# Two-layer mixed sequence model: sparse attention, mLSTM, RG-LRU, RWKV and feed-forward

A Trainium2 kernel in Tile, and a series of changes to it. Each change is traced through the code, then its result is given.

The kernel keeps the residual stream for 512 tokens and 1024 features in SBUF, with a copy in DRAM while a mixing block uses its tiles, and runs two kinds of mixing block and feed-forward block over it. Linear layers stream weight units, split each fp32 operand into a high and a low part, and accumulate three products per slice of the contraction in a PSUM bank before an evacuation function reads it. The stages are Python generators that `together` steps in turn, so matrix work is traced between the vector and scalar steps of attention, mLSTM, RG-LRU and the RWKV recurrence. The RWKV part works on eight chunks of 64 tokens: `prep` builds scaled operands for four head pairs, `invert` and `ready` prepare the triangular inverses, and `chain` carries the states. Tiles come from tagged pools with a fixed number of slots, and semaphores follow from the traced reads and writes.

## The inputs

The reference program's inputs, by name, type and shape:

~~~text
x: float32 [1, 512, 1024]
positions: int32 [1, 512]
norm_mix: float32 [2, 1024]
w_in: float32 [2, 1024, 8272]
mlstm_conv_w: float32 [2, 4, 1024]
mlstm_conv_b: float32 [2, 1024]
mlstm_i_bias: float32 [2, 4]
mlstm_f_bias: float32 [2, 4]
mlstm_norm: float32 [2, 512]
rglru_conv_w: float32 [2, 4, 512]
rglru_conv_b: float32 [2, 512]
rglru_w_a: float32 [2, 8, 64, 64]
rglru_b_a: float32 [2, 512]
rglru_w_x: float32 [2, 8, 64, 64]
rglru_b_x: float32 [2, 512]
rglru_lambda: float32 [2, 512]
w_branch: float32 [2, 3, 512, 1024]
w_out: float32 [2, 1024, 1024]
norm_ffn: float32 [2, 1024]
ffn_up: float32 [2, 1024, 6144]
ffn_conv_w: float32 [2, 3, 3072]
ffn_conv_b: float32 [2, 3072]
ffn_down: float32 [2, 3072, 1024]
norm_final: float32 [1024]
c_2: float32 [1, 1024]
ada_w_2: float32 [2, 1024, 6144]
ada_b_2: float32 [2, 6144]
norm1_g_2: float32 [2, 1024]
w_in_2: float32 [2, 1024, 4384]
v_down_2: float32 [1, 1024, 32]
mu_shift_2: float32 [2, 1824]
mu_v_2: float32 [1, 32]
w0_2: float32 [2, 512]
w_up_2: float32 [2, 64, 512]
a0_2: float32 [2, 512]
a_up_2: float32 [2, 64, 512]
v0_2: float32 [1, 512]
v_up_2: float32 [1, 32, 512]
g_up_2: float32 [2, 160, 512]
k_k_2: float32 [2, 512]
k_a_2: float32 [2, 512]
r_k_2: float32 [2, 8, 64]
lnx_g_2: float32 [2, 512]
lnx_b_2: float32 [2, 512]
pool_w_2: float32 [2, 4, 128, 128]
pool_scale_2: float32 [2, 512]
proj_a_2: float32 [2, 512, 1024]
proj_b_2: float32 [2, 512, 1024]
w_out_2: float32 [2, 1024, 1024]
norm2_g_2: float32 [2, 1024]
w_gu_2: float32 [2, 1024, 5632]
w_down_2: float32 [2, 2816, 1024]
final_g_2: float32 [1024]
~~~

## The kernel

This version passes the check below. Parts that the changes do not touch are left out, as marked.

~~~python
from contextlib import ExitStack, contextmanager
import ml_dtypes
import numpy as np
import concourse.bass as bass
import concourse.tile as tile
from concourse import mybir
from concourse._compat import with_exitstack
F32 = mybir.dt.float32
BF16 = mybir.dt.bfloat16
F32R = mybir.dt.float32r
I32 = mybir.dt.int32
ACTF = mybir.ActivationFunctionType
ALU = mybir.AluOpType
S = 512
DM = 1024
KD = 8
DEPTH = 2
MB = 4
NH_M = 4
DFF1 = 3072
DFF2 = 2816
UNIT = 1024
EPS_N = 1e-6
EPS_GN = 64e-5
NEG = -1e30
TOPK = 128
RWC = 64
PW = (2, 4, 8, 16)
EXP_HALF = 0.6065306597126334
# ... lines 30 to 61 left out
UNITS = weight_units()
UIDX = {(k, g): i for i, (k, g, _, _) in enumerate(UNITS)}
VEC = {}
# ... lines 65 to 80 left out
NVEC = _vec_plan()
SMALL = {}
# ... lines 83 to 89 left out
NSMALL = _small_plan()
CST = {}
# ... lines 92 to 129 left out
def pack(inp):
    inp = {k: np.asarray(v) for k, v in inp.items()}
    W = {}
# ... lines 133 to 150 left out
    for l in range(DEPTH):
        w = inp["w_in"][l]
        def c1(n):
            return w[:, OFF1[n][0]:OFF1[n][1]]
# ... lines 155 to 202 left out
        mu3[:96] = np.tile(mu[1792:1824], 3)
        s3 = np.tile(s3, 3)
# ... lines 205 to 239 left out
        psm(("gv", l), np.tile(inp["g_up_2"][l][128:], (3, 1)))
# ... lines 241 to 264 left out
def kernel_body(ctx: ExitStack, tc: tile.TileContext, aps: dict, out: bass.AP, taps=None, stop=None,
                           start=None):
    nc = tc.nc
    V, A, G, T = nc.vector, nc.scalar, nc.gpsimd, nc.tensor
    taps = taps or {}
    cp = ctx.enter_context(tc.tile_pool(name="cp", bufs=1))
    wp = ctx.enter_context(tc.tile_pool(name="wp", bufs=2))
    sp = ctx.enter_context(tc.tile_pool(name="sp", bufs=4))
    cur = {n: (ctx.enter_context(tc.tile_pool(name="u" + n, bufs=b)), "u") for n, b in (("h", 16), ("v", 4))}
    dp = ctx.enter_context(tc.tile_pool(name="dp", bufs=1, space=bass.MemoryType.DRAM))
    @contextmanager
    def phase(sb, ps):
        with ExitStack() as e:
            new = {k: (e.enter_context(tc.tile_pool(name="u" + k, bufs=n)), "u") for k, n in sb.items()}
            new.update({k: (e.enter_context(tc.tile_pool(name="p" + k, bufs=n, space=bass.MemoryType.PSUM)), "p")
# ... lines 280 to 285 left out
    def first_of(*tags):
        return next(t for t in tags if t in cur)
    def U(name, tag, shape=(128, 512), dt=F32):
        return cur[tag][0].tile(list(shape), dt, name=name, tag="u" + tag)
    def SM(name, n, bufs=4):
        return sp.tile([128, n], F32, name=name, tag=name, bufs=bufs)
    def MX(name, tag="lin", banks=1):
        return cur[tag][0].tile([128, banks * 512], F32, name=name, tag="p" + tag)
    def tap(name, tiles):
        if name in taps:
            o = taps[name]
            for i, t in enumerate(tiles):
                nc.scalar.dma_start(o[i], t.bitcast(F32) if t.dtype == F32R else t)
# ... lines 299 to 302 left out
    def load_consts(b):
        if b == 0:
            cst[0] = cp.tile([128, NC0], F32, name="cst0")
            A.dma_start(cst[0], aps["c0"])
            return
        t = cp.tile([128, NC2 + NC3 // 2], F32, name=f"cst{b}", tag="cblk")
# ... lines 309 to 314 left out
    vec = cp.tile([128, NVEC], F32, name="vec")
    x2 = [cp.tile([128, 2, S], F32, name=f"x{k}") for k in range(KD // 2)]
    x = [t[:, i] for t in x2 for i in range(2)]
    sums2 = cp.tile([128, 2 * S], F32, name="sums")
    sums = [sums2[:, i * S:i * S + S] for i in range(2)]
    def pair(dram, i, sl):
        return dram[i * 256:i * 256 + 256, sl].rearrange("(k p) s -> p k s", k=2)
# ... lines 322 to 324 left out
    def C(n, lo=0, hi=None):
        k, a, b = CST[n]
        return cst[k][:, a + lo:(b if hi is None else a + hi)]
    def VC(k, l=0):
        a, b = VEC[k, l]
        return vec[:, a:b]
    ident = C("ident")
    parted = []
    def split(src, nm, tag, scale=1.0, ltag=None):
        H = U(nm + "H", tag, dt=F32R)
        L = U(nm + "L", ltag or tag, dt=F32R)
# ... lines 336 to 343 left out
    def wunit(key, g, tag=None, sub=None):
# ... lines 345 to 348 left out
        raw = wp.tile([128, UNIT], F32, name="raw", tag="raw", bufs=3)
        if tag:
            hl = [[U("w" + p, tag, dt=F32R) for _ in range(2)] for p in "hl"]
        else:
            hl = [[wp.tile([128, UNIT // 2], F32R, name="w" + p, tag="w" + p, bufs=5) for _ in range(2)] for p in "hl"]
# ... lines 354 to 362 left out
        def part(k, c):
            o = slice(k % kc * n + c.start, k % kc * n + c.stop)
            return [t[:, o] for t in cut[k // kc]]
        return part
    HALVES = (slice(0, S // 2), slice(S // 2, S))
    ALL = slice(0, S)
# ... lines 369 to 375 left out
    def behind():
        return tc.issue_after(newest[0])
# ... lines 378 to 381 left out
    def run_soon():
        while soon:
            soon.pop(0)()
    def lin_fm(*a, **k):
        for _ in lin_steps(*a, **k):
            pass
    def lin_steps(key, mts, hs, evac, first=0, last=0, tag="lin", fine=0):
        kt = len(hs)
        gm = UNIT // (kt * 128)
        units = {}
        spare = first_of("fm", "f", "e")
        def fetch(m, tag):
            if m // gm not in units:
                units[m // gm] = wunit(key, m // gm, tag, G.tensor_tensor if fine else None)
        def part(m, ps, sl, k):
            wh, wl = units[m // gm](k, slice((m % gm) * 128, (m % gm) * 128 + 128))
            for i, (w_, h_) in enumerate(((wh, hs[k][0]), (wh, hs[k][1]), (wl, hs[k][0]))):
                mm = T.matmul(ps[:, sl], w_, h_[:, sl], start=(k == 0 and i == 0), stop=(k == kt - 1 and i == 2))
            newest[:] = [mm.ins]
            run_later(2 if sl is ALL else 1)
        if first:
            ps = [MX("lnt", t) for t in {"T2": ("T2",) * 3,
                                         "x": ("x", "x", "x", "lin")}[first_of("T2", "x")][:first]]
            for m in range(first):
                fetch(m, spare if m > 1 else None)
                if m and begun:
                    begun.pop()()
            for sl in HALVES:
                for m0 in range(0, first, 2):
                    for k in range(kt):
                        for m in range(m0, min(m0 + 2, first)):
                            part(m, ps[m], sl, k)
                run_later()
            for m in range(first):
                evac(m, ps[m])
                yield True
        for m in range(first, mts - last):
            units = {g: u for g, u in units.items() if g >= m // gm}
            fetch(m, None)
            t = tag if isinstance(tag, str) else tag[m % len(tag)]
            ps = MX("lnt", t, 2)[:, :512] if t == "a2" else MX("lnt", t)
            for k in range(kt):
                part(m, ps, ALL, k)
                if k == 3:
                    run_soon()
                if fine and k % fine == fine - 1 and k < kt - 1:
                    yield False
            evac(m, ps)
            yield True
        for m in range(mts - last, mts):
            fetch(m, spare)
        for sl in HALVES if last else ():
            for m in range(mts - last, mts):
                ps = MX("lnt", tag)
                for k in range(kt):
                    part(m, ps, sl, k)
                evac(m, ps, sl)
                yield True
    def lin_tokens(key, l, hs, evac):
        units = []
        ps = [MX("lnt", t) for t in ("pb", "pb", "lin", "lin")]
        for c in range(4):
            units.append(wunit((key % c, l), 0, "fm" if c > 1 else None, G.tensor_tensor if begun and c < 2 else None))
# ... lines 445 to 458 left out
    def tm_steps(key, hs, evac, first=0, fine=0):
# ... lines 460 to 465 left out
        for t in range(4):
# ... lines 467 to 470 left out
            yield
    def rsqrt(v, n, nm):
        y = SM(nm + "y", n)
        t = SM(nm + "t", n)
        V.tensor_scalar(y.bitcast(I32), v.bitcast(I32), -0.5, float(0x5F3759DF), op0=ALU.mult, op1=ALU.add)
        for _ in range(3):
            V.tensor_mul(t, y, y)
            V.scalar_tensor_tensor(t, t, -0.5, v, op0=ALU.mult, op1=ALU.mult)
            V.scalar_tensor_tensor(y, t, 1.5, y, op0=ALU.add, op1=ALU.mult)
        return y
# ... lines 481 to 491 left out
    def bcast(r, dst, sl):
# ... lines 493 to 495 left out
        R = MX("R", first_of("pb", "ch", "nm"))
# ... lines 497 to 519 left out
    def normed(g, shift=None):
        hs = [(U("hH", "h", dt=F32R), U("hL", "h", dt=F32R)) for _ in range(KD)]
        def half(sl):
            for k in range(KD):
                h = U("hn", "v", (128, 256))
                V.scalar_tensor_tensor(h, x[k][:, sl], g[:, k:k + 1], sums[0][:, sl], op0=ALU.mult, op1=ALU.mult)
                H, L = hs[k][0][:, sl], hs[k][1][:, sl]
# ... lines 527 to 551 left out
        def one():
            later.extend([[D1, lambda: next(st[0])], [D2, spread]])
# ... lines 554 to 557 left out
    def gain_shift(name, l):
# ... lines 559 to 568 left out
        return gn, mods[l][:, 0:8]
    def taps_conv(ps, taps_w, bias, nt, tag="v"):
        y = U("cv", tag)
        A.activation(y, ps, ACTF.Identity, bias=bias, scale=taps_w[nt - 1])
# ... lines 573 to 575 left out
    def both(*gens):
        gens = [iter(g_) for g_ in gens]
        while gens:
# ... lines 579 to 581 left out
            yield
    def together(*gens):
        for _ in both(*gens):
            pass
    def lent(gen, n):
        for _ in range(n):
            if next(gen, gen) is gen:
                return
            yield
    def merge(*a, **k):
        for _ in merge_steps(*a, **k):
            pass
    def merge_steps(key_g, key_b, l, hs, ys, merged, tag, ytag, fine=0, done=None, bank="lin"):
        yhl = [split(y, "y", ytag, sc) for y, sc in ys]
        gt = []
        def evg(m, ps):
            t = U("gt", tag)
            A.activation(t, ps, ACTF.Tanh, scale=0.5)
            gt.append(t)
        def evb(m, ps):
            if merged[m] is None:
                t = U("mg", tag)
                V.scalar_tensor_tensor(t, gt[m], 1.0, ps, op0=ALU.add, op1=ALU.mult)
                merged[m] = t
            else:
                t = U("mt", tag)
                i = V.scalar_tensor_tensor(t, gt[m], 1.0, ps, op0=ALU.add, op1=ALU.mult)
                G.tensor_tensor(merged[m], merged[m], t, op=ALU.add)
                if done and m:
                    with tc.issue_after(i.ins):
                        done(m - 1)
        sg, sb = lin_steps((key_g, l), 8, hs, evg, tag=bank, fine=fine), lin_steps((key_b, l), 8, yhl, evb, tag=bank, fine=fine)
        for _ in range(8):
            for st in sg, sb:
                while not next(st):
                    yield
                yield
    CS = {}
    angles = []
    def rope_tables():
# ... lines 622 to 635 left out
        MAGIC = 12582912.0
# ... lines 637 to 661 left out
    def rope_ev(lst, nm, tag):
        def ev(m, ps):
            q = U("rq", "t")
            A.copy(q, ps)
            o = U("ro", "t")
            rope(q, 128, o, ps)
            lst.append(split(o, nm, tag))
        return ev
    def dsa_mask(j, qi, kid, wcol, masks):
        wd = 128 * (j + 1)
        acc = U("sc", "sc")
        for h in range(8):
            e, p = h % 2, h // 2
            ps = MX("is", "pb")
            qe = qi[p][e]
            for i, t in enumerate(kid):
                T.matmul(ps[:, :wd], qe[:, j * 128:j * 128 + 128], t[:, :wd], start=(i == 0), stop=(i == 1))
            rl = U("rl", "rl")
            A.activation(rl[:, :wd], ps[:, :wd], ACTF.Relu, scale=64 ** -0.5 * 8 ** -0.5)
            w_ = wcol[:, j, 4 + h:5 + h]
            if h == 0:
                V.tensor_scalar(acc[:, :wd], rl[:, :wd], w_, None, op0=ALU.mult)
            else:
                V.scalar_tensor_tensor(acc[:, :wd], rl[:, :wd], w_, acc[:, :wd], op0=ALU.mult, op1=ALU.add)
            yield
        V.tensor_add(acc[:, wd - 128:wd], acc[:, wd - 128:wd], C("dmask"))
        for r in range(TOPK // 8):
            m8 = SM("m8", 8)
            V.max(m8, acc[:, :wd])
            V.match_replace(acc[:, :wd], m8, acc[:, :wd], -3e38)
            yield
        V.tensor_scalar(acc[:, :wd], acc[:, :wd], -2e38, NEG, op0=ALU.is_gt, op1=ALU.mult)
        masks[j] = acc[:, :wd]
    def dsa_attend(j, q, k, v, mk, yc):
        wd = 128 * (j + 1)
        pv = MX("pv", "pv")
# ... lines 698 to 725 left out
        def values(p):
            for i in range(j + 1):
                for h in (2 * p, 2 * p + 1):
                    r = slice(64 * (h % 2), 64 * (h % 2) + 64)
                    T.matmul(pv[r, p * 128:p * 128 + 128], v[i][:, h * 64:h * 64 + 64],
                             pts[h][:, i * 128:i * 128 + 128], start=(i == 0), stop=(i == j))
# ... lines 732 to 744 left out
        for p in range(4):
            A.copy(yc[p][:, j * 128:j * 128 + 128], pv[:, p * 128:p * 128 + 128])
    def dsa(q, k, v, masks, yc):
        for j in range(4):
            while j not in masks:
                yield
            yield from dsa_attend(j, q, k, v, masks[j], yc)
    def mgates(smt, l, out):
        ifb = VC("ifb", l)
        r = slice(64, 68)
        rf = slice(96, 100)
        T1 = sums[0]
        G.memset(T1, 0.0)
        V.tensor_copy(pick[r], ident[r, 64:68])
        af = U("af", "rl")
        A.activation(af[r], smt[rf], ACTF.Abs, bias=ifb[rf], scale=1.0)
        A.activation(af[r], af[r], ACTF.Exp, scale=-1.0)
        yield
        A.activation(af[r], af[r], ACTF.Ln, bias=1.0)
        ls = U("ls", "rl")
        V.tensor_scalar(ls[r], smt[rf], ifb[rf], 0.0, op0=ALU.add, op1=ALU.min)
        yield
        V.tensor_scalar(T1[r], smt[r], ifb[r], None, op0=ALU.add)
        yield
        V.tensor_sub(ls[r], ls[r], af[r])
        yield
        g = af
        V.tensor_tensor_scan(g[r], C("ones")[r, 0:1].to_broadcast([4, S]), ls[r], 0.0, op0=ALU.mult, op1=ALU.add)
        yield
        yield
        m = sums[1]
        V.tensor_tensor_scan(m[r], ls[r], T1[r], 0.0, op0=ALU.add, op1=ALU.max)
        yield
        yield
        V.tensor_sub(ls[r], g[r], m[r])
        V.tensor_sub(T1[r], T1[r], g[r])
        A.activation(T1[rf], m[r], ACTF.Exp, scale=-1.0)
        yield
        Gt = [U("GtH", "t", dt=F32R), U("GtL", "fd", dt=F32R)]
        A.copy(Gt[0][r], ls[r])
        V.tensor_sub(Gt[1][r], ls[r], Gt[0][r].bitcast(F32))
        out.extend([T1, Gt])
        yield
    pick = sp.tile([128, 4], F32R, name="pick", tag="pick", bufs=1)
    def mlstm(T1, Gt, q, k, v, mo, ya):
# ... lines 790 to 796 left out
        for h in range(4):
# ... lines 798 to 805 left out
            P = []
            for i in range(4):
                D = U("D", "t")
# ... lines 809 to 811 left out
                sp_ = MX("sp", "pb")
                T.matmul(sp_[:, i * 128:], k[h][:, i * 128:i * 128 + 128], q[h][:, i * 128:], start=True, stop=True)
                V.scalar_tensor_tensor(D[:, i * 128:], sp_[:, i * 128:], 0.25 * 128 ** -0.5, D[:, i * 128:],
                                       op0=ALU.mult, op1=ALU.mult)
# ... lines 816 to 818 left out
            num = U("num", "sc", (128, 4, 129))
            st = SM("bst", 24, 2).rearrange("p (t c) -> p t c", t=4)
            mv = SM("bmv", 8, 2).rearrange("p (t c) -> p t c", t=4)
            for j in range(4):
                o = MX("o", "pb")
# ... lines 824 to 828 left out
                yield
            dn = SM("dn", 4, 2)
            V.scalar_tensor_tensor(dn, num[:, :, 128], -1.0, num[:, :, 128], op0=ALU.mult, op1=ALU.max)
            V.tensor_tensor(dn, dn, col[:, :, 32 + h], op=ALU.max)
            rd = SM("rd", 4, 2)
            V.reciprocal(rd, dn)
            vv = SM("vv", 4, 2)
            V.tensor_mul(vv, mv[:, :, 1], rd)
            V.tensor_mul(vv, vv, rd)
            V.tensor_scalar(vv, vv, EPS_N, None, op0=ALU.add)
            rs = rsqrt(vv, 4, "mrs")
            V.tensor_mul(rd, rd, rs)
            yield
            def give(h, num, mv, rd):
                for j in range(4):
                    V.tensor_scalar(num[:, j, :128], num[:, j, :128], mv[:, j, 0:1], rd[:, j:j + 1], op0=ALU.subtract,
                                    op1=ALU.mult)
                for _ in range(3):
                    yield
                yt = MX("yt", "pb")
                for j in range(4):
                    T.transpose(yt[:, j * 128:j * 128 + 128], num[:, j, :128], ident)
                V.scalar_tensor_tensor(mo[h], mo[h], 1.0, yt, op0=ALU.add, op1=ALU.mult)
                ya.append(mo[h])
            rest = give(h, num, mv, rd)
        for _ in rest:
            yield
        yield
    def rglru(l, xc, gl):
        for t in gl:
            A.activation(t, t, ACTF.Gelu_apprx_tanh)
        tmp = U("spl", "t")
        spl, t0, hb = tmp[:, 0:4], tmp[:, 4:8], tmp[:, 8:16]
        lam = VC("lam", l)
        A.activation(t0, lam, ACTF.Abs)
        A.activation(t0, t0, ACTF.Exp, scale=-1.0)
        A.activation(t0, t0, ACTF.Ln, bias=1.0)
        V.tensor_scalar(spl, lam, -1.0, 0.0, op0=ALU.mult, op1=ALU.max)
        V.tensor_add(spl, spl, t0)
        V.tensor_scalar(spl, spl, 2.0, None, op0=ALU.mult)
        V.tensor_scalar(hb[:, 0:4], VC("rba", l), 0.5, None, op0=ALU.mult)
        V.tensor_scalar(hb[:, 4:8], VC("rbx", l), 0.5, None, op0=ALU.mult)
        wax = {}
        for nm in ("wa", "wx"):
# ... lines 873 to 897 left out
    def ffn(l, hs, chunks, names, glu, upd, nxt):
# ... lines 899 to 904 left out
        order = sorted(range(len(chunks)), key=lambda c: (c > 0) * chunks[c])
        def gates(c):
            def ev(m, ps):
                gs[c][m] = glu(c, m, ps)
            lin_fm((names[0] % c, l), chunks[c], hs, ev, first=4 if c == order[0] else 0)
# ... lines 910 to 924 left out
    def add1(m, ps, sl=ALL):
        return V.tensor_add(x[m][:, sl], x[m][:, sl], ps[:, sl])
# ... lines 927 to 937 left out
    xd = dp.tile([8, 128, 512], F32, name="xd")
    def mix1(l):
# ... lines 940 to 960 left out
        soon.append(columns)
        kf = U("kf", "t")
        rope(smt, 64, kf)
        kid = []
        qi, q, k = [], [], []
        masks = {0: C("dmask")}
        roped = []
        def ev_qi(m, ps):
# ... lines 969 to 972 left out
            if m:
                with tc.issue_after(i.ins):
                    if m == 1:
                        A.dma_start(kf[64:128], kf[0:64])
                        kid.extend(split(kf, "k", "fd"))
                    heads(m - 1)
        def heads(m):
            o = roped[m]
            qi.append([])
            for e in range(2):
                t = U("qe", "fm", dt=F32R)
                high, low = slice(64 * e, 64 * e + 64), slice(64 - 64 * e, 128 - 64 * e)
                A.copy(t[high], o[high])
                V.tensor_sub(t[low], o[high], t[high].bitcast(F32))
                qi[m].append(t)
        def chosen(pace):
            n = 0
            for _ in range(4):
                yield
            for j in (1, 2, 3):
                for _ in dsa_mask(j, qi, kid, wcol, masks):
                    yield
                    n += 100 - pace[j - 1]
                    while n >= pace[j - 1]:
                        n -= pace[j - 1]
                        yield
        def keys():
            banks = ("lin", "pv", "lin", "a2")
            yield from lin_steps(("aq", l), 4, hs, rope_ev(q, "q", "fm"), tag=banks, fine=1)
            yield from lin_steps(("ak", l), 4, hs, rope_ev(k, "k", "fd"), tag=banks, fine=1)
        lin_fm(("qi", l), 4, hs, ev_qi, tag=("lin", "lin", "pv"))
        heads(3)
        fill = chosen((50, 60, 60))
        together(keys(), lent(fill, 60))
        yc = [U("yc", "fd") for _ in range(4)]
        cw, cb = VC("cw", l), VC("cb", l)
        qk, mv, mo = [], [], []
        def ev_qk(m, ps):
            y = taps_conv(ps, [cw[:, t * 8 + m:t * 8 + m + 1] for t in range(4)], cb[:, m:m + 1], 4)
            s = x[m]
            A.activation(s, y, ACTF.Tanh, scale=0.5)
            V.scalar_tensor_tensor(s, s, 1.0, y, op0=ALU.add, op1=ALU.mult)
            qk.append(s)
# ... lines 1016 to 1020 left out
        def ev_mo(m, ps):
            t = U("mo", "fm")
            A.activation(t, ps, ACTF.Tanh, scale=0.5)
            mo.append(t)
        def beside():
            QK = lin_steps(("qk", l), 8, hs, ev_qk, fine=1)
            MV = tm_steps(("mv", l), hs, ev_mv, fine=1)
            MO = lin_steps(("mo", l), 4, hs, ev_mo, fine=1)
            for g_ in (QK, MV, MO):
                yield from g_
        gated = []
        def gates():
            while 3 not in masks:
                yield
            yield from mgates(smt, l, gated)
        dense = beside()
        for _ in lent(dense, 6):
            pass
        together(dsa(q, k, v, masks, yc), fill, gates(), dense)
        del q, k, v, qi, kid
        tap(f"yc{l}", yc)
        rcw, rcb = VC("rcw", l), VC("rcb", l)
        ya, xc, gl = [], [], []
        def ev_rx(m, ps):
            xc.append(taps_conv(ps, [rcw[:, t * 4 + m:t * 4 + m + 1] for t in range(4)], rcb[:, m:m + 1], 4, "fd"))
        def ev_rg(m, ps):
            gl.append(U("rg", "fd"))
            A.copy(gl[m], ps)
        def beside():
            yield from lin_steps(("rx", l), 4, hs, ev_rx, fine=2)
            yield from lin_steps(("rg", l), 4, hs, ev_rg, fine=2)
            yield from merge_steps("g2", "br2", l, hs, [(y, 1.0) for y in yc], merged, "fd", "fd", 2, None,
                                   ("lin", "pv", "lin", "a2"))
        merged = [None] * 8
        fill = beside()
        together(mlstm(*gated, qk[:4], qk[4:], mv, mo, ya), lent(fill, 42))
        tap(f"ya{l}", ya)
        endstage(f"mix{l}")
        mnh = SM("mnh", 4, 1)
        with tc.issue_after(settled[0]):
            V.tensor_scalar(mnh, VC("mn", l), 0.5, None, op0=ALU.mult)
        together(rglru(l, xc, gl), fill)
        tap(f"yb{l}", gl)
        for i in range(KD // 2):
# ... lines 1065 to 1067 left out
            else:
                nc.sync.dma_start(x2[i], pair(aps["xT"], i, ALL))
        merge("g0", "br0", l, hs, [(y, mnh[:, i:i + 1]) for i, y in enumerate(ya)], merged, "fd", "fd", bank=("lin", "pb"))
        mhl = []
        def halve(m):
            mhl.append(split(merged[m], "m", "fd", 0.5))
        merge("g1", "br1", l, hs, [(y, 1.0) for y in gl], merged, "fd", "fm", 0, halve, ("lin", "pb"))
        halve(7)
        lin_fm(("out", l), 8, mhl, finishing(8, add1, "ffn1", l), last=4)
# ... lines 1077 to 1092 left out
    def final_norm(g):
        def half(sl):
            for k in range(KD):
                A.activation(x[k][:, sl], x[k][:, sl], ACTF.Copy, scale=g[:, k:k + 1])
                E = G if sl is HALVES[0] or k % 3 == 2 else V
# ... lines 1098 to 1101 left out
    mods = [cp.tile([128, 48], F32, name=f"mod{l}") for l in range(DEPTH)]
    gains = [cp.tile([128, 16], F32, name=f"gain{l}") for l in range(DEPTH)]
# ... lines 1104 to 1130 left out
    def small(nm, l, tag):
        t = U("sm_" + nm, tag)
        lo = SMALL[nm, l][0]
        nc.sync.dma_start(t, aps["small"][:, lo:lo + 512])
        return t
    vfd = dp.tile([4, 128, 512], F32, name="vfd")
# ... lines 1137 to 1141 left out
    def mix2(l):
# ... lines 1143 to 1163 left out
        def smalls():
            wsm.update({n: small(n, l, "f") for n in ("wa2", "gv")})
        begun.append(smalls)
        lin_fm(("2s", l), 3, hs, shift_ev(ss, 12, "ss", "f"), first=3)
        A.activation(ss[0][0:64], ss[0][0:64], ACTF.Tanh)
        for i in (1, 2):
            n = 128 if i == 1 else 96
            A.activation(ss[i][:n], ss[i][:n], ACTF.Tanh, scale=0.5)
            V.tensor_scalar(ss[i][:n], ss[i][:n], 0.5, 0.5, op0=ALU.mult, op1=ALU.add)
        rows = {"wup": ("wa2", 0, 64), "aup": ("wa2", 64, 128), "vup": ("gv", 96, 128)}
        def lora(nm, src, i, tag="T2"):
            ps = MX("lo", tag)
            n, lo, hi = rows[nm]
            T.matmul(ps, wsm[n][lo:hi, i * 128:i * 128 + 128], src[lo:hi], start=True, stop=True)
            return ps
        for k in range(KD):
            if fused:
                V.scalar_tensor_tensor(x[k], x[k], VC("nfin")[:, k:k + 1], sums[1], op0=ALU.mult, op1=ALU.mult)
            nc.sync.dma_start(xd[k], x[k])
        rw = Rwkv(l, ss, rr, kf, vf, y, lora, hb)
        def preps(p):
            while len(kf) <= p:
                yield
            yield from rw.prep(p)
            while len(rr) <= p:
                yield
            rw.prep_r(p)
        def kr():
            banks = ("lin", "lin", "T2")
            yield from lin_steps(("2k", l), 4, hs, shift_ev(kf, 4, "kf", "f"), tag=banks, fine=2)
            yield from lin_steps(("2r", l), 4, hs, shift_ev(rr, 0, "rr", "f"), tag=banks, fine=2)
        together(kr(), *[preps(p) for p in range(4)])
        def ev_vf(m, ps):
            t = U("vs", "v")
            A.activation(vf[m], ps, ACTF.Identity, bias=0.0, scale=om[:, 8 + m:9 + m])
            A.activation(t, ps, ACTF.Identity, bias=0.0, scale=mu[:, 8 + m:9 + m])
            G.tensor_tensor(vf[m][:, 1:], vf[m][:, 1:], t[:, :S - 1], op=ALU.add)
            rw.values(m)
            later.append([14, lambda: rw.bonus(m)])
        pwt = small("pw", l, "f")
        yb, pooled = [], []
        def ev_p(g, ps):
            z = U("yb2", "f")
            A.copy(z, ps)
            yb.append(z)
            later.append([20, lambda: pool(g)])
        def pool(g):
            win, z = PW[g], yb[g]
# ... lines 1212 to 1216 left out
            V.tensor_sub(d[:, :win], d[:, :win], z[:, :win])
            V.scalar_tensor_tensor(d[:, win:], d[:, win:], 1.0 / win, z[:, win:], op0=ALU.mult, op1=ALU.subtract)
            def project():
                p2 = MX("p2")
                T.matmul(p2, pwt[:, g * 128:g * 128 + 128], d, start=True, stop=True)
                A.copy(z, p2)
                pooled.append(z)
            later.insert(0, [14, project])
        merged = [None] * 8
        psc = VC("ps", l)
        gt1 = []
        def ev_g1(m, ps):
            gt1.append(U("gt1", "bk%d" % (m // 4)))
            A.activation(gt1[m], ps, ACTF.Tanh, scale=0.5)
        def ev_b1(m, ps):
            merged[m] = U("mg", "f")
            V.scalar_tensor_tensor(merged[m], gt1[m], 1.0, ps, op0=ALU.add, op1=ALU.mult)
        def beside():
            yield from lin_steps(("2v", l), 4, hs, ev_vf, tag=("lin", "T2"), fine=2)
            yield from lin_steps(("2p", l), 4, hs, ev_p, fine=2)
            for n, st in enumerate(lin_steps(("2g1", l), 8, hs, ev_g1, fine=2)):
                yield
                if n % 2 and len(yhl1) < len(pooled) and n >= 22:
                    i = len(yhl1)
                    yhl1.append(split(pooled[i], "y", "f", psc[:, i:i + 1]))
        def tails():
            for _ in range(4):
                yield
            rw.tail()
        yhl1 = []
        fill = beside()
        for _ in lent(fill, 4):
            pass
        together(rw.invert(), lent(fill, 27))
        rw.begin()
        NQ = S // (2 * RWC)
        together(rw.ready(0), lent(fill, 5))
        for Q in range(NQ - 1):
            together(tails(), rw.chain(Q), rw.ready(Q + 1), lent(fill, 9))
        for _ in fill:
            pass
        run_later()
        while len(yhl1) < 4:
            i = len(yhl1)
            yhl1.append(split(pooled[i], "y", "f", psc[:, i:i + 1]))
        wg, sg = split(small("g0", l, "f"), "g", "f"), split(ss[1], "s", "f")
        wt, st = U("wt", "f", dt=F32R), U("st", "f", dt=F32R)
        for t, src, lo in ((wt, wsm["gv"], slice(32, 64)), (st, ss[2], slice(64, 96))):
            A.copy(t[0:96], src[0:96])
            V.tensor_sub(t[lo], src[lo], t[lo].bitcast(F32))
        together(tails(), rw.chain(NQ - 1), lin_steps(("2pr1", l), 8, yhl1, ev_b1, fine=2))
        gt0 = []
        def ev_g0(m, ps):
            gt0.append(U("gt0", "f"))
            A.activation(gt0[m], ps, ACTF.Tanh, scale=0.5)
        def gate():
            for p in range(4):
                yield
                gp = MX("gp", "ch")
                o = slice(p * 128, p * 128 + 128)
                for i, (w_, s_) in enumerate(((wg[0], sg[0]), (wg[0], sg[1]), (wg[1], sg[0]), (wt[0:96], st[0:96]))):
# ... lines 1278 to 1280 left out
        yhl = []
        together(lin_steps(("2g0", l), 8, hs, ev_g0, fine=4), gate())
        tap(f"2ya{l}", y)
        endstage(f"2mix{l}")
        for k in range(KD):
            nc.sync.dma_start(x[k], xd[k])
        def ev_b0(m, ps):
            t = U("mt", "f")
            i = V.scalar_tensor_tensor(t, gt0[m], 1.0, ps, op0=ALU.add, op1=ALU.mult)
            G.tensor_tensor(merged[m], merged[m], t, op=ALU.add)
            if m:
                with tc.issue_after(i.ins):
                    halve(m - 1)
        mhl = []
        def halve(m):
            mhl.append(split(merged[m], "m", "bk%d" % (m // 4), 0.5, "ar"))
        lin_fm(("2pr0", l), 8, yhl, ev_b0, tag="T2")
        halve(7)
        lin_fm(("2out", l), 8, mhl, finishing(8, upd(md, 16), "ffn2", l), last=4)
        tap(f"2xm{l}", x)
        endstage(f"2xm{l}")
    def ffn2(l):
        md = mods[l]
        hs = ready.pop()
        def glu(c, m, ps):
# ... lines 1306 to 1310 left out
            return fin
        ffn(l, hs, [4] * 5 + [2], ("2fg%d", "2fu%d", "2fd%d"), glu, upd(md, 40), ("mix2", l + 1) if l < DEPTH - 1 else ("final", 0))
        tap(f"2xf{l}", x)
    def c4(t):
        return t.rearrange("p (c t) -> p c t", c=4)
    def msk(n, hi=128):
        return C(n)[:hi].unsqueeze(1).to_broadcast([hi, 4, CST[n][2] - CST[n][1]])
    class Rwkv:
        NC = S // RWC
        def __init__(self, l, ss, rr, kf, vf, y, lora, hb):
            self.l, self.ss, self.rr, self.kf, self.vf, self.y, self.lora, self.hb = l, ss, rr, kf, vf, y, lora, hb
            self.AR, self.BK, self.W, self.k2 = [], [], [], []
            self.ka = SM("ka", 8, 2)
            with tc.issue_after(settled[0]):
                V.tensor_scalar(self.ka[:, 0:4], VC("ka", l), 0.5, None, op0=ALU.mult)
                V.tensor_scalar(self.ka[:, 4:8], VC("ka", l), -0.5, 1.0, op0=ALU.mult, op1=ALU.add)
            self.wc = SM("wc", self.NC * 4, 2).rearrange("p (c q) -> p c q", c=self.NC)
            self.AH, self.BKT, self.tails, self.sq = {}, {}, [], []
            self.st = None
        def prep(self, p):
            l, ss, kf, lora, hb, NC = self.l, self.ss, self.kf, self.lora, self.hb, self.NC
            ps, ps2 = lora("wup", ss[0], p), lora("aup", ss[0], p)
            lw = U("lw", "f")
            A.activation(lw, ps, ACTF.Tanh, bias=hb[:, p:p + 1], scale=0.5)
            G.tensor_scalar(lw, lw, -0.5 * EXP_HALF, -0.5 * EXP_HALF, op0=ALU.mult, op1=ALU.add)
            Lc = U("Lc", "f")
            V.tensor_tensor_scan(Lc, C("cs"), lw, 0.0, op0=ALU.mult, op1=ALU.add)
            a = U("a", "f")
            A.activation(a, ps2, ACTF.Tanh, bias=hb[:, 4 + p:5 + p], scale=0.5)
            yield
            kcol = VC("kk", l)[:, p:p + 1]
            sq = U("ksq", "f")
            self.sq.append(A.activation(sq, kf[p], ACTF.Square, scale=kcol).ins)
            yield
            n2 = MX("n2", "ch")
            for t in range(4):
                T.matmul(n2[:, 2 * t:2 * t + 2], sq[:, t * 128:t * 128 + 128], C("hsel"), start=True, stop=True)
            nv = SM("knv", 8)
            V.tensor_scalar(nv, n2[:, 0:8], 1e-24, None, op0=ALU.max)
            rn = rsqrt(nv, 8, "kn")
            for _ in range(3):
                yield
            while len(self.sq) < min(p + 2, 4):
                yield
            rb = U("rnb", "f", (128, 8, 64))
            with tc.issue_after(self.sq[-1]):
                A.copy(rb, rn.unsqueeze(2).to_broadcast([128, 8, 64]))
            yield
            yield
            Rn = MX("Rn", "ch")
            for t in range(4):
                T.transpose(Rn[:, t * 128:t * 128 + 128], rb[:, 2 * t:2 * t + 2].rearrange("p h d -> p (h d)"), ident)
            kk = U("kkn", "f")
            V.scalar_tensor_tensor(kk, kf[p], kcol, Rn, op0=ALU.mult, op1=ALU.mult)
            k2 = U("k2", "f")
            A.activation(k2, a, ACTF.Identity, bias=self.ka[:, 4 + p:5 + p], scale=self.ka[:, p:p + 1])
            G.tensor_tensor(k2, k2, kf[p], op=ALU.mult)
            yield
            W = U("W", "f")
            A.activation(W, Lc, ACTF.Exp)
            Wi = U("Wi", "f")
            A.activation(Wi, Lc, ACTF.Exp, scale=-1.0)
            G.tensor_tensor(Lc, Lc, lw, op=ALU.subtract)
            A.activation(Lc, Lc, ACTF.Exp)
            V.scalar_tensor_tensor(a, a, 1.0, kk, op0=ALU.add, op1=ALU.mult)
            G.tensor_copy(self.wc[:, :, p], W.rearrange("p (c t) -> p c t", c=NC)[:, :, RWC - 1])
            yield
            for q in range(2):
                hs_ = slice(q * 256, q * 256 + 256)
                bk = U("bk", "bk%d" % q, (128, 4, 2, 64))
                for h in range(2):
                    r = slice(64 * h, 64 * h + 64)
                    V.scalar_tensor_tensor(bk[r, :, h], c4(a[r, hs_]), 0.5, c4(Wi[r, hs_]), op0=ALU.mult, op1=ALU.mult)
                    G.tensor_tensor(bk[r, :, 1 - h], c4(k2[r, hs_]), c4(Wi[r, hs_]), op=ALU.mult)
                ar = U("ar", "ar", (128, 4, 2, 64))
                V.tensor_mul(ar[:, :, 0], c4(Lc[:, hs_]), c4(kk[:, hs_]))
                self.BK.append(bk)
                self.AR.append(ar)
            self.W.append(W)
            self.k2.append(k2)
        def prep_r(self, p):
            rr = self.rr[p]
            for q in range(2):
                hs_ = slice(q * 256, q * 256 + 256)
                V.tensor_mul(self.AR[2 * p + q][:, :, 1], c4(self.W[p][:, hs_]), c4(rr[:, hs_]))
            V.scalar_tensor_tensor(rr, rr, VC("rk", self.l)[:, p:p + 1], self.k2[p], op0=ALU.mult, op1=ALU.mult)
        def values(self, p):
            vf, y = self.vf, self.y
            if self.l:
                nc.sync.dma_start(y[p], vfd[p])
                ps = self.lora("vup", self.ss[2], p, tag="ch")
                sv = U("sv", "f")
                A.activation(sv, ps, ACTF.Tanh, bias=self.hb[:, 8 + p:9 + p], scale=0.5)
                G.tensor_tensor(y[p], y[p], vf[p], op=ALU.subtract)
                V.scalar_tensor_tensor(sv, sv, 1.0, y[p], op0=ALU.add, op1=ALU.mult)
                V.scalar_tensor_tensor(vf[p], sv, 0.5, vf[p], op0=ALU.mult, op1=ALU.add)
            else:
                nc.sync.dma_start(vfd[p], vf[p])
        def bonus(self, p):
            bp = MX("bp")
            T.matmul(bp, C("bones"), self.rr[p], start=True, stop=True)
            V.tensor_mul(self.y[p], self.vf[p], bp)
        def begin(self):
            self.states = [t.rearrange("p (i q v) -> p i q v", i=2, q=4)[:, i] for t in sums for i in range(2)]
        def invert(self):
            AR, BK, NC = self.AR, self.BK, self.NC
            room = U("room", "room", (128, 2 * S))
            src = self.inv = room.rearrange("q (t x) -> q t x", t=32)
            for c in range(NC):
                ams = [c4(MX("am", "T2")) for _ in range(2)]
                for p in range(4):
                    for h in range(2):
                        r = slice(64 * h, 64 * h + 64)
                        T.matmul(ams[h][:, p], BK[2 * p + c // 4][r, c % 4].rearrange("p s t -> p (s t)"),
                                 AR[2 * p + c // 4][r, c % 4].rearrange("p s t -> p (s t)"), start=True, stop=True)
                for h in range(2):
                    ah = self.AH[c, h] = U("ah", "f", (128, 4, 128))
                    V.tensor_mul(ah, ams[h], msk("mA"))
                    for e in range(2):
                        r = slice(64 * h + 32 * e, 64 * h + 32 * e + 32)
                        A.activation(src[r, :, 4 * c:4 * c + 4],
                                     ah[r, :, 32 * e:32 * e + 32].rearrange("s p t -> s t p"), ACTF.Copy, scale=-1.0)
                if c % 2:
                    yield
            V.transpose(sums2, room)
            Tn = sums2.rearrange("q (t s) -> q t s", t=32)
            V.memset(sums2[:, ::33], 1.0)
            for j in range(1, 31):
                mid = 32 - (31 - j) // 2
                cut = [(lo, hi, U("tm", "f")[:, :(hi - lo) * j].rearrange("q (t s) -> q t s", t=hi - lo))
                       for lo, hi in ((j + 1, mid), (mid, 32)) if lo < hi]
                for lo, hi, m in cut:
                    V.tensor_tensor(m, Tn[:, lo:hi, j:j + 1].to_broadcast([128, hi - lo, j]),
                                    Tn[:, j:j + 1, :j].to_broadcast([128, hi - lo, j]), op=ALU.mult)
                for lo, hi, m in cut:
                    V.tensor_add(Tn[:, lo:hi, :j], Tn[:, lo:hi, :j], m)
                if j % 2 == 0:
                    yield
            V.transpose(room, sums2)
        def ready(self, Q):
            BK = self.BK
            tn = U("tn", "f", (128, 16, 32))
            X = U("X", "f", (128, 16, 32))
            px = MX("px", "T2").rearrange("p (q c) -> p q c", q=16)
            four = [(e, slice(64 * h, 64 * h + 32), slice(64 * h + 32, 64 * h + 64), self.AH[2 * Q + e, h])
                    for e in range(2) for h in range(2)]
            for n, (i, up, lo, ah) in enumerate(four):
                c = 2 * Q + i
                for e, r in enumerate((up, lo)):
                    cp_ = (A.copy, V.tensor_copy, G.tensor_copy)[(2 * n + e) % 3] if Q else V.tensor_copy
                    cp_(ah[r, :, 32 * e:32 * e + 32].rearrange("s p t -> s t p"), self.inv[r, :, 4 * c:4 * c + 4])
            yield
            for i, up, lo, ah in four:
                V.transpose(tn[up, 4 * i:4 * i + 4], ah[up, :, 0:32])
            yield
            for p in range(4):
                for i, up, lo, ah in four:
                    T.matmul(px[lo, 4 * i + p], ah[up, p, 32:64], tn[up, 4 * i + p], start=True, stop=True)
            A.copy(X[32:64, 0:8], px[32:64, 0:8])
            A.copy(X[96:128, 0:8], px[96:128, 0:8])
            yield
            for e in range(2):
                c = 2 * Q + e
                bt = c4(MX("bt", "T2"))
                for p in range(4):
                    T.transpose(bt[:, p], BK[2 * p + c // 4][:, c % 4].rearrange("p s t -> p (s t)"), ident)
                bkt = U("bkt", "f", (128, 4, 128))
                A.copy(bkt, bt)
                for p in range(4):
                    self.BKT[p, c] = bkt[:, p]
                yield
            p2 = MX("p2", "T2").rearrange("p (q c) -> p q c", q=16)
            for p in range(4):
                for i, up, lo, ah in four:
                    T.matmul(p2[up, 4 * i + p], X[lo, 4 * i + p], ah[lo, p, 32:64], start=True, stop=True)
            for i, up, lo, ah in four:
                A.activation(ah[up, :, 32:64], p2[up, 4 * i:4 * i + 4], ACTF.Copy, scale=-1.0)
            yield
        def chain(self, Q):
# ... lines 1490 to 1507 left out
            R = MX("R1", "ch").rearrange("p (e q v) -> p e q v", e=2, q=4)
# ... lines 1509 to 1516 left out
            for e in range(2):
# ... lines 1518 to 1521 left out
                if st is not None:
                    R = pv4(MX("R", "ch"))
# ... lines 1524 to 1646 left out
def kernel(**inputs):
# ... lines 1648 to 1652 left out
    for name, a in pack(inputs).items():
        arrays[f"in_{name}_dram"] = a
        aps[name] = nc.dram_tensor(f"in_{name}_dram", a.shape, mybir.dt.from_np(a.dtype), kind="ExternalInput").ap()
    out = nc.dram_tensor("out_0_dram", (DM, S), F32, kind="ExternalOutput").ap()
# ... lines 1657 to 1661 left out
~~~

## The check

Each version is built for the chip and then run in the instruction-level simulator with its race detector on. The run must end, and the outputs must be finite and agree with the reference within bounds. A version can fail by a data race (a PSUM bank conflict among them), a semaphore race, a deadlock, NaN or inf, wrong values, a read of memory that it has not written, or a refusal by the build. The simulator fills memory that was never written with NaN and refuses most reads of bytes that still belong to an earlier tile. Tile gives a tile its slot at its first write; tiles of one tag take their slots in the order in which the code first writes them, while other ready work may be reordered; a deadlock over slots is found when the kernel is built.

## Change 1, to the kernel above

~~~diff
--- before.py
+++ after.py
@@ -997,7 +997,7 @@
                         n -= pace[j - 1]
                         yield
         def keys():
-            banks = ("lin", "pv", "lin", "a2")
+            banks = ("lin", "lin", "pv")
             yield from lin_steps(("aq", l), 4, hs, rope_ev(q, "q", "fm"), tag=banks, fine=1)
             yield from lin_steps(("ak", l), 4, hs, rope_ev(k, "k", "fd"), tag=banks, fine=1)
         lin_fm(("qi", l), 4, hs, ev_qi, tag=("lin", "lin", "pv"))
@@ -1033,10 +1033,7 @@
             while 3 not in masks:
                 yield
             yield from mgates(smt, l, gated)
-        dense = beside()
-        for _ in lent(dense, 6):
-            pass
-        together(dsa(q, k, v, masks, yc), fill, gates(), dense)
+        together(dsa(q, k, v, masks, yc), fill, gates(), beside())
         del q, k, v, qi, kid
         tap(f"yc{l}", yc)
         rcw, rcb = VC("rcw", l), VC("rcb", l)
@@ -1319,13 +1316,15 @@
         NC = S // RWC
         def __init__(self, l, ss, rr, kf, vf, y, lora, hb):
             self.l, self.ss, self.rr, self.kf, self.vf, self.y, self.lora, self.hb = l, ss, rr, kf, vf, y, lora, hb
-            self.AR, self.BK, self.W, self.k2 = [], [], [], []
+            self.AR, self.BK, self.W, self.k2 = {}, {}, {}, {}
             self.ka = SM("ka", 8, 2)
             with tc.issue_after(settled[0]):
                 V.tensor_scalar(self.ka[:, 0:4], VC("ka", l), 0.5, None, op0=ALU.mult)
                 V.tensor_scalar(self.ka[:, 4:8], VC("ka", l), -0.5, 1.0, op0=ALU.mult, op1=ALU.add)
+            self.eb = SM("eb", 1, 2)
+            G.memset(self.eb, -0.5 * EXP_HALF)
             self.wc = SM("wc", self.NC * 4, 2).rearrange("p (c q) -> p c q", c=self.NC)
-            self.AH, self.BKT, self.tails, self.sq = {}, {}, [], []
+            self.AH, self.BKT, self.tails, self.sq, self.rn = {}, {}, [], [], []
             self.st = None
         def prep(self, p):
             l, ss, kf, lora, hb, NC = self.l, self.ss, self.kf, self.lora, self.hb, self.NC
@@ -1381,13 +1380,14 @@
                 for h in range(2):
                     r = slice(64 * h, 64 * h + 64)
                     V.scalar_tensor_tensor(bk[r, :, h], c4(a[r, hs_]), 0.5, c4(Wi[r, hs_]), op0=ALU.mult, op1=ALU.mult)
-                    G.tensor_tensor(bk[r, :, 1 - h], c4(k2[r, hs_]), c4(Wi[r, hs_]), op=ALU.mult)
+                    V.tensor_mul(bk[r, :, 1 - h], c4(k2[r, hs_]), c4(Wi[r, hs_]))
                 ar = U("ar", "ar", (128, 4, 2, 64))
-                V.tensor_mul(ar[:, :, 0], c4(Lc[:, hs_]), c4(kk[:, hs_]))
-                self.BK.append(bk)
-                self.AR.append(ar)
-            self.W.append(W)
-            self.k2.append(k2)
+                V.tensor_mul(ar[:, :, 0, 1:], c4(W[:, hs_])[:, :, :RWC - 1], c4(kk[:, hs_])[:, :, 1:])
+                A.copy(ar[:, :, 0, 0], c4(kk[:, hs_])[:, :, 0])
+                self.BK[2 * p + q] = bk
+                self.AR[2 * p + q] = ar
+            self.W[p] = W
+            self.k2[p] = k2
         def prep_r(self, p):
             rr = self.rr[p]
             for q in range(2):
@@ -1417,7 +1417,7 @@
             room = U("room", "room", (128, 2 * S))
             src = self.inv = room.rearrange("q (t x) -> q t x", t=32)
             for c in range(NC):
-                ams = [c4(MX("am", "T2")) for _ in range(2)]
+                ams = [c4(MX("am", ("T2", "ch")[c % 2])) for _ in range(2)]
                 for p in range(4):
                     for h in range(2):
                         r = slice(64 * h, 64 * h + 64)
~~~

The change reassigns PSUM tags in `keys` and `invert`, starts `beside()` without its six-step lead, keys `AR`, `BK`, `W` and `k2` by index, and builds `ar[:, :, 0]` from shifted `W`. Two things are to be checked: whether shifted `W` times `kk`, with `kk` alone in each block's first column, equals the former product, and whether `am` tiles under `ch` obtain slots beside that tag's other users.

`tensor_tensor_scan` forms `Lc[t] = cs[t] * Lc[t-1] + lw[t]`, so the former factor `exp(Lc - lw)` is `exp(cs[t] * Lc[t-1])`. `c4` cuts a 256-column half into four blocks of 64, the chunk length `RWC`. The scan restarts at each chunk, which is why `wc` can take `W` at `RWC - 1` as that chunk's decay. Inside a block the factor is `W[t-1]`, and the shifted slices give 63 products. In column 0 the exponent is 0 and the factor 1, so the copy of `kk` is exact. `prep_r` fills the index-1 half, and keys 0 to 7 are those that `invert` reads.

`together(kr(), ...)` ends before `invert` starts, so every `n2` and `Rn` has been read by traced instructions. Beside `invert`, `values` takes a `lora` tile under `ch` with one reader, `A.activation(sv, ps, ...)`. The four odd `c` claim eight `am` tiles. Four matmuls on finished `BK` and `AR` write each, and one `V.tensor_mul(ah, ams[h], msk("mA"))` reads it. The two tiles of a pair are open together, but neither's matmuls or read need the other, and ready work may be reordered. No release depends on a later `ch` tile, so the claims are met in code order.

Verdict: it passes the check.

Result: the version passed the check.

## Change 2, to the kernel above

~~~diff
--- before.py
+++ after.py
@@ -1199,7 +1199,6 @@
             A.activation(t, ps, ACTF.Identity, bias=0.0, scale=mu[:, 8 + m:9 + m])
             G.tensor_tensor(vf[m][:, 1:], vf[m][:, 1:], t[:, :S - 1], op=ALU.add)
             rw.values(m)
-            later.append([14, lambda: rw.bonus(m)])
         pwt = small("pw", l, "f")
         yb, pooled = [], []
         def ev_p(g, ps):
@@ -1248,6 +1247,8 @@
         for _ in lent(fill, 4):
             pass
         together(rw.invert(), lent(fill, 27))
+        for m in range(4):
+            later.insert(m, [8, lambda m=m: rw.bonus(m)])
         rw.begin()
         NQ = S // (2 * RWC)
         together(rw.ready(0), lent(fill, 5))
@@ -1324,33 +1325,40 @@
             with tc.issue_after(settled[0]):
                 V.tensor_scalar(self.ka[:, 0:4], VC("ka", l), 0.5, None, op0=ALU.mult)
                 V.tensor_scalar(self.ka[:, 4:8], VC("ka", l), -0.5, 1.0, op0=ALU.mult, op1=ALU.add)
+            self.eb = SM("eb", 1, 2)
+            G.memset(self.eb, -0.5 * EXP_HALF)
             self.wc = SM("wc", self.NC * 4, 2).rearrange("p (c q) -> p c q", c=self.NC)
-            self.AH, self.BKT, self.tails, self.sq = {}, {}, [], []
+            self.AH, self.BKT, self.tails, self.sq, self.rn = {}, {}, [], [], []
             self.st = None
         def prep(self, p):
             l, ss, kf, lora, hb, NC = self.l, self.ss, self.kf, self.lora, self.hb, self.NC
             ps, ps2 = lora("wup", ss[0], p), lora("aup", ss[0], p)
             lw = U("lw", "f")
             A.activation(lw, ps, ACTF.Tanh, bias=hb[:, p:p + 1], scale=0.5)
-            G.tensor_scalar(lw, lw, -0.5 * EXP_HALF, -0.5 * EXP_HALF, op0=ALU.mult, op1=ALU.add)
+            a = U("a", "f")
+            A.activation(a, ps2, ACTF.Tanh, bias=hb[:, 4 + p:5 + p], scale=0.5)
+            A.activation(lw, lw, ACTF.Identity, bias=self.eb, scale=-0.5 * EXP_HALF)
             Lc = U("Lc", "f")
             V.tensor_tensor_scan(Lc, C("cs"), lw, 0.0, op0=ALU.mult, op1=ALU.add)
-            a = U("a", "f")
-            A.activation(a, ps2, ACTF.Tanh, bias=hb[:, 4 + p:5 + p], scale=0.5)
             yield
             kcol = VC("kk", l)[:, p:p + 1]
             sq = U("ksq", "f")
             self.sq.append(A.activation(sq, kf[p], ACTF.Square, scale=kcol).ins)
             yield
-            n2 = MX("n2", "ch")
+            if p % 2 == 0:
+                self.n2 = MX("n2", "ch")
+            n2 = self.n2
             for t in range(4):
-                T.matmul(n2[:, 2 * t:2 * t + 2], sq[:, t * 128:t * 128 + 128], C("hsel"), start=True, stop=True)
-            nv = SM("knv", 8)
-            V.tensor_scalar(nv, n2[:, 0:8], 1e-24, None, op0=ALU.max)
-            rn = rsqrt(nv, 8, "kn")
+                T.matmul(n2[:, 8 * (p % 2) + 2 * t:8 * (p % 2) + 2 * t + 2], sq[:, t * 128:t * 128 + 128], C("hsel"),
+                         start=True, stop=True)
+            if p % 2:
+                nv = SM("knv", 16)
+                V.tensor_scalar(nv, n2[:, 0:16], 1e-24, None, op0=ALU.max)
+                self.rn.append(rsqrt(nv, 16, "kn"))
+            while len(self.rn) <= p // 2:
+                yield
+            rn = self.rn[p // 2][:, 8 * (p % 2):8 * (p % 2) + 8]
             for _ in range(3):
-                yield
-            while len(self.sq) < min(p + 2, 4):
                 yield
             rb = U("rnb", "f", (128, 8, 64))
             with tc.issue_after(self.sq[-1]):
@@ -1364,16 +1372,13 @@
             V.scalar_tensor_tensor(kk, kf[p], kcol, Rn, op0=ALU.mult, op1=ALU.mult)
             k2 = U("k2", "f")
             A.activation(k2, a, ACTF.Identity, bias=self.ka[:, 4 + p:5 + p], scale=self.ka[:, p:p + 1])
-            G.tensor_tensor(k2, k2, kf[p], op=ALU.mult)
-            yield
+            V.tensor_mul(k2, k2, kf[p])
             W = U("W", "f")
             A.activation(W, Lc, ACTF.Exp)
-            Wi = U("Wi", "f")
-            A.activation(Wi, Lc, ACTF.Exp, scale=-1.0)
-            G.tensor_tensor(Lc, Lc, lw, op=ALU.subtract)
-            A.activation(Lc, Lc, ACTF.Exp)
+            A.activation(Lc, Lc, ACTF.Exp, scale=-1.0)
+            Wi = Lc
             V.scalar_tensor_tensor(a, a, 1.0, kk, op0=ALU.add, op1=ALU.mult)
-            G.tensor_copy(self.wc[:, :, p], W.rearrange("p (c t) -> p c t", c=NC)[:, :, RWC - 1])
+            A.copy(self.wc[:, :, p], W.rearrange("p (c t) -> p c t", c=NC)[:, :, RWC - 1])
             yield
             for q in range(2):
                 hs_ = slice(q * 256, q * 256 + 256)
@@ -1381,9 +1386,10 @@
                 for h in range(2):
                     r = slice(64 * h, 64 * h + 64)
                     V.scalar_tensor_tensor(bk[r, :, h], c4(a[r, hs_]), 0.5, c4(Wi[r, hs_]), op0=ALU.mult, op1=ALU.mult)
-                    G.tensor_tensor(bk[r, :, 1 - h], c4(k2[r, hs_]), c4(Wi[r, hs_]), op=ALU.mult)
+                    V.tensor_mul(bk[r, :, 1 - h], c4(k2[r, hs_]), c4(Wi[r, hs_]))
                 ar = U("ar", "ar", (128, 4, 2, 64))
-                V.tensor_mul(ar[:, :, 0], c4(Lc[:, hs_]), c4(kk[:, hs_]))
+                V.tensor_mul(ar[:, :, 0, 1:], c4(W[:, hs_])[:, :, :RWC - 1], c4(kk[:, hs_])[:, :, 1:])
+                A.copy(ar[:, :, 0, 0], c4(kk[:, hs_])[:, :, 0])
                 self.BK.append(bk)
                 self.AR.append(ar)
             self.W.append(W)
@@ -1417,7 +1423,7 @@
             room = U("room", "room", (128, 2 * S))
             src = self.inv = room.rearrange("q (t x) -> q t x", t=32)
             for c in range(NC):
-                ams = [c4(MX("am", "T2")) for _ in range(2)]
+                ams = [c4(MX("am", ("T2", "ch")[c % 2])) for _ in range(2)]
                 for p in range(4):
                     for h in range(2):
                         r = slice(64 * h, 64 * h + 64)
~~~

The change computes `rsqrt` once per pair of `prep` calls, reuses `Lc` as `Wi`, moves Pool work to other engines, biases `lw` through `self.eb`, and queues `bonus` after `invert`. Two things are to be checked: whether `self.n2` holds both halves of a pair when `rsqrt` reads it, and whether the `prep` generators append to `BK`, `AR`, `W` and `k2` in the order of `p`.

`prep(0)` allocates `self.n2` and writes columns 0 to 7; `prep(1)` writes 8 to 15 and then reads `n2[:, 0:16]`. Every matmul there is a whole group with `start=True`. The Trainium skill's page "PSUM — Partial Sum Buffer" states that such a start clears written-bits, not data. `kf` fills in order, so the even half is traced first, and `rsqrt` reads both halves.

The even generator waits in `while len(self.rn) <= p // 2:`. The odd one appends to `self.rn` and passes that loop in the same step. `together` lists `preps(0)` ahead of `preps(1)`, so the even one has already looked in that round and leaves one round later. Both then need six more steps to reach `self.BK.append(bk)`, and the odd one appends first.

So `BK[0]`, `AR[0]`, `W[0]` and `k2[0]` belong to p = 1, while `self.wc[:, :, p]` and `rr[p]` go by p. `Lc` spans down to 64 × -0.6065 = -38.8, so `Wi` ranges up to 7e16, and the chunk decay in `wc` that should cancel it now comes from another head pair. Repeated over 8 chunks, the recurrence can leave fp32's range.

Verdict: it produces NaN or inf.

Result: the version produced NaN or inf.

~~~text
NonfiniteError: gst_20482 has 82 nonfinite elements, 10.677083333333332%
~~~

## Change 3, to the kernel above

~~~diff
--- before.py
+++ after.py
@@ -1199,7 +1199,6 @@
             A.activation(t, ps, ACTF.Identity, bias=0.0, scale=mu[:, 8 + m:9 + m])
             G.tensor_tensor(vf[m][:, 1:], vf[m][:, 1:], t[:, :S - 1], op=ALU.add)
             rw.values(m)
-            later.append([14, lambda: rw.bonus(m)])
         pwt = small("pw", l, "f")
         yb, pooled = [], []
         def ev_p(g, ps):
@@ -1248,6 +1247,8 @@
         for _ in lent(fill, 4):
             pass
         together(rw.invert(), lent(fill, 27))
+        for m in range(4):
+            later.insert(m, [8, lambda m=m: rw.bonus(m)])
         rw.begin()
         NQ = S // (2 * RWC)
         together(rw.ready(0), lent(fill, 5))
@@ -1325,32 +1326,37 @@
                 V.tensor_scalar(self.ka[:, 0:4], VC("ka", l), 0.5, None, op0=ALU.mult)
                 V.tensor_scalar(self.ka[:, 4:8], VC("ka", l), -0.5, 1.0, op0=ALU.mult, op1=ALU.add)
             self.wc = SM("wc", self.NC * 4, 2).rearrange("p (c q) -> p c q", c=self.NC)
-            self.AH, self.BKT, self.tails, self.sq = {}, {}, [], []
+            self.AH, self.BKT, self.tails, self.sq, self.rn = {}, {}, [], [], []
             self.st = None
         def prep(self, p):
             l, ss, kf, lora, hb, NC = self.l, self.ss, self.kf, self.lora, self.hb, self.NC
             ps, ps2 = lora("wup", ss[0], p), lora("aup", ss[0], p)
             lw = U("lw", "f")
             A.activation(lw, ps, ACTF.Tanh, bias=hb[:, p:p + 1], scale=0.5)
-            G.tensor_scalar(lw, lw, -0.5 * EXP_HALF, -0.5 * EXP_HALF, op0=ALU.mult, op1=ALU.add)
+            a = U("a", "f")
+            A.activation(a, ps2, ACTF.Tanh, bias=hb[:, 4 + p:5 + p], scale=0.5)
+            A.activation(lw, lw, ACTF.Copy, bias=-0.5 * EXP_HALF, scale=-0.5 * EXP_HALF)
             Lc = U("Lc", "f")
             V.tensor_tensor_scan(Lc, C("cs"), lw, 0.0, op0=ALU.mult, op1=ALU.add)
-            a = U("a", "f")
-            A.activation(a, ps2, ACTF.Tanh, bias=hb[:, 4 + p:5 + p], scale=0.5)
             yield
             kcol = VC("kk", l)[:, p:p + 1]
             sq = U("ksq", "f")
             self.sq.append(A.activation(sq, kf[p], ACTF.Square, scale=kcol).ins)
             yield
-            n2 = MX("n2", "ch")
+            if p % 2 == 0:
+                self.n2 = MX("n2", "ch")
+            n2 = self.n2
             for t in range(4):
-                T.matmul(n2[:, 2 * t:2 * t + 2], sq[:, t * 128:t * 128 + 128], C("hsel"), start=True, stop=True)
-            nv = SM("knv", 8)
-            V.tensor_scalar(nv, n2[:, 0:8], 1e-24, None, op0=ALU.max)
-            rn = rsqrt(nv, 8, "kn")
+                T.matmul(n2[:, 8 * (p % 2) + 2 * t:8 * (p % 2) + 2 * t + 2], sq[:, t * 128:t * 128 + 128], C("hsel"),
+                         start=True, stop=True)
+            if p % 2:
+                nv = SM("knv", 16)
+                V.tensor_scalar(nv, n2[:, 0:16], 1e-24, None, op0=ALU.max)
+                self.rn.append(rsqrt(nv, 16, "kn"))
+            while len(self.rn) <= p // 2:
+                yield
+            rn = self.rn[p // 2][:, 8 * (p % 2):8 * (p % 2) + 8]
             for _ in range(3):
-                yield
-            while len(self.sq) < min(p + 2, 4):
                 yield
             rb = U("rnb", "f", (128, 8, 64))
             with tc.issue_after(self.sq[-1]):
@@ -1364,16 +1370,13 @@
             V.scalar_tensor_tensor(kk, kf[p], kcol, Rn, op0=ALU.mult, op1=ALU.mult)
             k2 = U("k2", "f")
             A.activation(k2, a, ACTF.Identity, bias=self.ka[:, 4 + p:5 + p], scale=self.ka[:, p:p + 1])
-            G.tensor_tensor(k2, k2, kf[p], op=ALU.mult)
-            yield
+            V.tensor_mul(k2, k2, kf[p])
             W = U("W", "f")
             A.activation(W, Lc, ACTF.Exp)
-            Wi = U("Wi", "f")
-            A.activation(Wi, Lc, ACTF.Exp, scale=-1.0)
-            G.tensor_tensor(Lc, Lc, lw, op=ALU.subtract)
-            A.activation(Lc, Lc, ACTF.Exp)
+            A.activation(Lc, Lc, ACTF.Exp, scale=-1.0)
+            Wi = Lc
             V.scalar_tensor_tensor(a, a, 1.0, kk, op0=ALU.add, op1=ALU.mult)
-            G.tensor_copy(self.wc[:, :, p], W.rearrange("p (c t) -> p c t", c=NC)[:, :, RWC - 1])
+            A.copy(self.wc[:, :, p], W.rearrange("p (c t) -> p c t", c=NC)[:, :, RWC - 1])
             yield
             for q in range(2):
                 hs_ = slice(q * 256, q * 256 + 256)
@@ -1381,9 +1384,10 @@
                 for h in range(2):
                     r = slice(64 * h, 64 * h + 64)
                     V.scalar_tensor_tensor(bk[r, :, h], c4(a[r, hs_]), 0.5, c4(Wi[r, hs_]), op0=ALU.mult, op1=ALU.mult)
-                    G.tensor_tensor(bk[r, :, 1 - h], c4(k2[r, hs_]), c4(Wi[r, hs_]), op=ALU.mult)
+                    V.tensor_mul(bk[r, :, 1 - h], c4(k2[r, hs_]), c4(Wi[r, hs_]))
                 ar = U("ar", "ar", (128, 4, 2, 64))
-                V.tensor_mul(ar[:, :, 0], c4(Lc[:, hs_]), c4(kk[:, hs_]))
+                V.tensor_mul(ar[:, :, 0, 1:], c4(W[:, hs_])[:, :, :RWC - 1], c4(kk[:, hs_])[:, :, 1:])
+                A.copy(ar[:, :, 0, 0], c4(kk[:, hs_])[:, :, 0])
                 self.BK.append(bk)
                 self.AR.append(ar)
             self.W.append(W)
@@ -1417,7 +1421,7 @@
             room = U("room", "room", (128, 2 * S))
             src = self.inv = room.rearrange("q (t x) -> q t x", t=32)
             for c in range(NC):
-                ams = [c4(MX("am", "T2")) for _ in range(2)]
+                ams = [c4(MX("am", ("T2", "ch")[c % 2])) for _ in range(2)]
                 for p in range(4):
                     for h in range(2):
                         r = slice(64 * h, 64 * h + 64)
~~~

The change shares one `rsqrt` between two `prep` generators, reuses `Lc` as `Wi`, forms `lw` by an `ACTF.Copy` with immediate bias, and queues `bonus` after `invert`. Two things are to be checked: whether the entries of `AR`, `BK`, `W` and `k2` stand at the positions that `p` indexes, and whether `W`, computed before `Lc` is overwritten, supplies the right factor for `ar[:, :, 0]`.

`prep(1)` computes the shared `rsqrt`, appends it to `self.rn`, and finds `len(self.rn) <= p // 2` already false. `prep(0)` was stepped earlier in that round, as `[preps(p) for p in range(4)]` lists it first, and had yielded in that `while`. It goes on in the next round. From the `while` each has six yields: three, two after `rnb`, one after `wc`. So `prep(1)` reaches `self.W.append(W)` a round before `prep(0)`, and `prep(3)` likewise before `prep(2)`.

The lists hold p = 1, 0, 3, 2. `prep_r(0)` multiplies `rr[0]` by the `W` of p = 1 into the `ar` tiles of p = 1. `self.wc[:, :, p]` is stored by p, so the `exp(-Lc)` inside `BK[0]`, up to e^38.8, stands beside the chunk decay of a different pair. Eight chunks of uncancelled factors can pass 3.4e38.

At the second place, `A.activation(W, Lc, ACTF.Exp)` reads `Lc` before the in-place `scale=-1.0` activation, a tracked write after read. `W[t-1]` equals `exp(Lc[t] - lw[t])` inside a block. That factor is right; the positions alone make the output non-finite.

Verdict: it produces NaN or inf.

Result: the version produced NaN or inf.

~~~text
NonfiniteError: gst_20480 has 82 nonfinite elements, 10.677083333333332%
~~~

## Change 4, to the kernel above

~~~diff
--- before.py
+++ after.py
@@ -418,8 +418,7 @@
         for m in range(first, mts - last):
             units = {g: u for g, u in units.items() if g >= m // gm}
             fetch(m, None)
-            t = tag if isinstance(tag, str) else tag[m % len(tag)]
-            ps = MX("lnt", t, 2)[:, :512] if t == "a2" else MX("lnt", t)
+            ps = MX("lnt", tag if isinstance(tag, str) else tag[m % len(tag)])
             for k in range(kt):
                 part(m, ps, ALL, k)
                 if k == 3:
@@ -843,8 +842,8 @@
                 for j in range(4):
                     V.tensor_scalar(num[:, j, :128], num[:, j, :128], mv[:, j, 0:1], rd[:, j:j + 1], op0=ALU.subtract,
                                     op1=ALU.mult)
-                for _ in range(3):
-                    yield
+                yield
+                yield
                 yt = MX("yt", "pb")
                 for j in range(4):
                     T.transpose(yt[:, j * 128:j * 128 + 128], num[:, j, :128], ident)
@@ -987,8 +986,6 @@
                 qi[m].append(t)
         def chosen(pace):
             n = 0
-            for _ in range(4):
-                yield
             for j in (1, 2, 3):
                 for _ in dsa_mask(j, qi, kid, wcol, masks):
                     yield
@@ -997,7 +994,7 @@
                         n -= pace[j - 1]
                         yield
         def keys():
-            banks = ("lin", "pv", "lin", "a2")
+            banks = ("lin", "lin", "pv")
             yield from lin_steps(("aq", l), 4, hs, rope_ev(q, "q", "fm"), tag=banks, fine=1)
             yield from lin_steps(("ak", l), 4, hs, rope_ev(k, "k", "fd"), tag=banks, fine=1)
         lin_fm(("qi", l), 4, hs, ev_qi, tag=("lin", "lin", "pv"))
@@ -1033,10 +1030,7 @@
             while 3 not in masks:
                 yield
             yield from mgates(smt, l, gated)
-        dense = beside()
-        for _ in lent(dense, 6):
-            pass
-        together(dsa(q, k, v, masks, yc), fill, gates(), dense)
+        together(dsa(q, k, v, masks, yc), fill, gates(), beside())
         del q, k, v, qi, kid
         tap(f"yc{l}", yc)
         rcw, rcb = VC("rcw", l), VC("rcb", l)
@@ -1049,8 +1043,7 @@
         def beside():
             yield from lin_steps(("rx", l), 4, hs, ev_rx, fine=2)
             yield from lin_steps(("rg", l), 4, hs, ev_rg, fine=2)
-            yield from merge_steps("g2", "br2", l, hs, [(y, 1.0) for y in yc], merged, "fd", "fd", 2, None,
-                                   ("lin", "pv", "lin", "a2"))
+            yield from merge_steps("g2", "br2", l, hs, [(y, 1.0) for y in yc], merged, "fd", "fd", 2)
         merged = [None] * 8
         fill = beside()
         together(mlstm(*gated, qk[:4], qk[4:], mv, mo, ya), lent(fill, 42))
~~~

The change drops the `a2` bank from `lin_steps`, moves its users to `lin` and `pv`, shortens the waits in `give` and `chosen`, and starts `beside()` without its six-step lead. Two things are to be checked: whether `qi`, `kid` and `wcol` are filled when `chosen` first enters `dsa_mask`, and whether the `lin` and `pv` slots come free in the order in which the interleaved generators claim them.

`lin_fm(("qi", l), ...)` runs to its end before `chosen` is created. In it `ev_qi` calls `heads(m - 1)` for m = 1, 2, 3, and at m = 1 extends `kid` with the split of `kf`. `heads(3)` follows, so `qi` has four pairs and `kid` two tiles. `soon.append(columns)` precedes this layer, and `run_soon()` fires at `k == 3` of its first m, so `columns` has run too. The four dropped yields stood after all of this. `dsa_mask` enters with its inputs traced, and their data dependencies order the reads.

In `keys`, m = 2 of `aq` and of `ak` takes `pv`; the other six tiles take `lin`. One generator makes them, and `evac(m, ps)` is traced before the next `MX("lnt", ...)`. `dsa_attend` claims its `pv` tile after `keys()` has ended.

In `merge_steps`, `while not next(st)` carries `sg` through its evacuation before `sb` takes a `lin` tile, so the pair never holds two open accumulations. For these `lin` and `pv` tiles the last read lies earlier in the code than the next claim of that tag, so no circle over their slots arises.

Verdict: it passes the check.

Result: the version passed the check.
